# A change to a kernel

A Trainium2 kernel in raw Bass. Each change is traced through the code before it is run; then its result is given, and at the end why.

## The inputs

From the reference program:

~~~python
D_MODEL = 1024
BATCH = 1
SEQ = 256
DEPTH = 2
HEAD_DIM = 64
ROPE_DIM = HEAD_DIM // 4
ROPE_THETA = 500000.0
NORM_EPS = 1e-6
Q_BLOCK = 128
SCALE = HEAD_DIM ** -0.5
NEG = -1e30
FORCE = 1e9
NSA_HEADS = 5
CMP_BLOCK = 32
CMP_STRIDE = 16
CMP_HIDDEN = 128
SLC_BLOCK = 64
SLC_TOPN = 16
WIN = 512
DSA_HEADS = 5
IDX_HEADS = 8
IDX_DIM = 32
IDX_ROPE_DIM = IDX_DIM // 4
DSA_TOPK_MAX = 256
DIL_PAIRS = ((128, 1), (512, 4), (2048, 16))
DIL_HEADS_PER_GROUP = 2
DIL_HEADS = len(DIL_PAIRS) * DIL_HEADS_PER_GROUP
DIL_KEYS = DIL_PAIRS[0][0] // DIL_PAIRS[0][1] + 1
D_MIX = (NSA_HEADS + DSA_HEADS + DIL_HEADS) * HEAD_DIM
D_FF = 2816
CONV_WIDTH = 3
IN_SPLITS = (
    NSA_HEADS * HEAD_DIM,
    HEAD_DIM, HEAD_DIM,
    HEAD_DIM, HEAD_DIM,
    HEAD_DIM, HEAD_DIM,
    3 * NSA_HEADS,
    DSA_HEADS * HEAD_DIM, HEAD_DIM, HEAD_DIM,
    IDX_HEADS * IDX_DIM, IDX_DIM, IDX_HEADS,
    DIL_HEADS * HEAD_DIM, DIL_HEADS * HEAD_DIM, DIL_HEADS * HEAD_DIM,
)
DEPTH_2 = 1
def setup_inputs(seed=0):
    out = dict(first_inputs(seed))
    for name, value in second_inputs(seed + 1).items():
        if name != "x":
            out[name + "_2"] = value
    return out
def setup_inputs(seed=0):
    import zlib
    import numpy as np
    out = dict(_drawn_inputs(seed))
    spreads = {}
    factors = {'cmp_pos': 4.847,
     'conv_b': 3.905,
     'lru_b_a_2': 64.0,
     'lru_b_x_2': 52.181,
     'hgrn_norm_2': 3.982,
     'lru_conv_b_2': 4.097}
    for name, (base, spread) in spreads.items():
        noise = np.random.default_rng([zlib.crc32(name.encode()), seed]).standard_normal(out[name].shape)
        drawn = base * np.exp(spread * noise) if base else spread * noise
        out[name] = jnp.asarray(drawn.astype(out[name].dtype))
    for name, factor in factors.items():
        out[name] = (out[name] * factor).astype(out[name].dtype)
    return out
~~~

## The kernel

This version passes the check below. Parts that the changes do not touch are left out, as marked.

~~~python
from contextlib import ExitStack
from itertools import zip_longest
import numpy as np
import concourse.bass as bass
from concourse import mybir
F32 = mybir.dt.float32
F32R = mybir.dt.float32r
BF16 = mybir.dt.bfloat16
ALU = mybir.AluOpType
ACT = mybir.ActivationFunctionType
AX = mybir.AxisListType
D = 1024
# ... lines 13 to 15 left out
NEG = -1e30
# ... lines 17 to 22 left out
BRANCHES = (3, 1, 0, 2)
# ... lines 24 to 51 left out
def stream_plan():
    plan = []
# ... lines 54 to 68 left out
        for half in range(2):
# ... lines 70 to 84 left out
        self.owner.prev = (self.sem, self.n)
# ... lines 86 to 95 left out
        self.e, self.counting, self.seen, self.prev = e, counting, {}, None
    def wait_ge(self, sem, value):
        if self.seen.get(sem.name, 0) < value:
            self.e.wait_ge(sem, value)
            self.seen[sem.name] = value
# ... lines 101 to 105 left out
def program(nc, wst, prm, msk, prm2, gains, lvl, x, out):
    ctx = ExitStack()
    with ctx:
# ... lines 109 to 112 left out
        plan = stream_plan()
        tile_at = {entry[1:5]: m for m, entry in enumerate(plan)}
# ... lines 115 to 122 left out
        hb2 = sb("hb2", [128, 8, 2, L], F32R)
# ... lines 124 to 130 left out
        rl = sb("rl", [128, 2, 512])
# ... lines 132 to 143 left out
        PB = [ctx.enter_context(nc.psum_tensor(f"pb{i}", [128, 512], F32)) for i in range(8)]
# ... lines 145 to 170 left out
        half = take(8)
# ... lines 172 to 179 left out
        gs = take(32)[:, 0:30].rearrange("p (t g) -> p t g", t=2)
        m8 = take(8)
        hx, h2, h3 = take(32), take(32), take(32)
        h5 = take(80)
        kcm = take(32)
        ce = take(160)
        cev = ce.rearrange("p (t h n) -> p t h n", t=2, h=5)
        cm, cd = take(10), take(10)
        cmv = cm.rearrange("p (t h) -> p t h", t=2)
        cdv = cd.rearrange("p (t h) -> p t h", t=2)
        den, nm, co = take(42), take(42), take(42)
        f6, w6, z4 = take(6), take(6), take(4)
        g0 = gs.rearrange("p t (h b) -> p t h b", b=3)
# ... lines 193 to 213 left out
        spread_r = rl[:, 1, 0:L]
# ... lines 215 to 227 left out
        def signals(owner, names):
            return [Signal(owner, sem(n)) for n in names.split()]
        (warm_mm, half_used, used, turned, mm_qk, mm_idx, mm_cmp, mm_kv, mm_cs, mm_score, mm_pt, mm_val, mm_last, mm_ce,
         mm_small, mm_level, spread) = pe_all = signals(
# ... lines 232 to 244 stand in the diff
        s_xh = [sem("s_x0"), sem("s_x1")]
        s_prm, s_msk, s_out, s_prm2, s_lvl, s_gb = (sem(n) for n in ("s_prm", "s_msk", "s_out", "s_prm2", "s_lvl", "s_gb"))
        def is_raw(m):
            return plan[m][0] == "raw"
        order = [m for m in range(NT) if not is_raw(m)]
        nth = {m: n for n, m in enumerate(order)}
        def landed(m):
            return s_raw[m % RAW], 16 * (m // RAW + 1)
        def on_pool(m):
            _, l, name, j, _, _ = plan[m]
            if l < 2:
# ... lines 256 to 262 stand in the diff
            return nth[m] % SPL
        def slot_before(m):
            return order[nth[m] - SPL] if nth[m] >= SPL else None
# ... lines 266 to 278 left out
        def full(slot, c, scale=1.0):
            return (c, 128, scale, [(slot, 0, 0, 128)])
# ... lines 281 to 299 left out
        SL, WI, DI, DS, NS = "slc", "win", "dil", "dsa", "nsa"
# ... lines 301 to 305 left out
        jobs = {2 * p + i: job for p, pair in enumerate(pairs) for i, job in enumerate(pair)}
        LAST = len(pairs) - 1
        THIRD = 8
        def halves_of(p):
            return [2 * p + i for i in range(len(pairs[p]))]
        def end_of(p):
            return 2 * p + len(pairs[p]) - 1
        def segment(k, h, t):
            if k in (SL, WI):
                return 21 * t + 2 * place[NS][h] + (k == WI), R + h // 2, 64 * (h % 2), C_VW if k == WI else C_VS
# ... lines 316 to 318 left out
        def feature(k, h):
            return {NS: h, DS: 5 + (h - 1) % 5, DI: 10 + h}[k]
        def weights_at(j):
            i = 2 * (j // 2 % 3) + j % 2
            return E[:, i, :] if i < 4 else XN[:, 0, 512 * (i - 4):512 * (i - 4) + 512]
        def turned_at(j):
# ... lines 325 to 330 stand in the diff
        def columns(j):
            return [segment(q, h, jobs[j][1])[0] for q, h in segments(j)]
        OUTB = {(0, 0): 4, (1, 0): 5, (0, 1): 0, (1, 1): 1}
# ... lines 334 to 347 left out
        def last_down(l, t, n):
            m = tile_at[l, "down", LAST_DOWN[l], 0]
            return used[m] if t and n else half_used[m, t, n]
# ... lines 351 to 364 left out
        def tensor_program(e):
# ... lines 366 to 522 left out
                def transposed(first, last):
                    for n in range(first, last + 1):
                        b = PAIRB[n]
                        bank_free(b)
                        for i, (c, w, _, _) in enumerate(turn_pairs[n]):
                            for t in range(2):
                                mm = e.transpose(PB[b][0:w, i * L + t * 128:i * L + t * 128 + 128], P[:, t, c:c + w], ident)
                        mm.then_inc(*mm_qk(l, n))
                        free[b] = qk(l, n)
# ... lines 532 to 603 left out
            def attention(l, transposed, evicted):
# ... lines 605 to 610 left out
                def mask_of(j):
                    k, t, hs = jobs[j]
# ... lines 613 to 618 left out
                def score_products(j):
                    k, t, hs = jobs[j]
# ... lines 621 to 630 left out
                def scores(p):
                    js = halves_of(p)
                    q.wait_ge(s_msk, 16)
                    for j in js:
                        k, t, hs = jobs[j]
                        n, ns = 128 * (t + 1), len(segments(j))
                        kept = [SW] if k == NS else [KB] if k == DS else [KD + h // 2 for h in hs]
# ... lines 638 to 650 left out
                                    mm.then_inc(*mm_score(l, j))
                    for j in js:
                        free[j % 2] = exped[l, j]
# ... lines 654 to 660 stand in the diff
                        mm.then_inc(*mm_pt(l, j))
                        free[b] = pt_done(j)[l, j]
                def value_products(j):
                    k, t, hs = jobs[j]
                    segs = segments(j)
                    for h in hs:
# ... lines 667 to 669 left out
                        ops = [(P[:, kt, segment(s, g, t)[3]:segment(s, g, t)[3] + 64],
                                turned_at(j)[:, 128 * (i * (t + 1) + kt):128 * (i * (t + 1) + kt) + 128])
                               for i, (s, g) in enumerate(segs) if g == h for kt in range(t + 1)]
                        if k == NS:
                            ops.append((vbd[:, h, :], QT[0:80, CT, 128 * t:128 * t + 128]))
                        for i, (vv, pp) in enumerate(ops):
                            yield o, vv, pp, i == 0, i == len(ops) - 1
                def values(p, *banks):
                    js = halves_of(p)
# ... lines 679 to 689 left out
                def hidden_turned():
                    q.wait_ge(*cmp_v[l, "hidden"])
# ... lines 692 to 695 left out
                def keys_and_values():
                    q.wait_ge(*cmp_v[l, "gelu"])
# ... lines 698 to 702 left out
                def compressed_scores():
                    q.wait_ge(*cmp_v[l, "vbd"])
# ... lines 705 to 720 left out
                def last_values():
                    m = tile_at[l, "in", 5, 0]
                    wh, wl = (w[:, 0:512].rearrange("p (k c) -> p k c", k=8) for w in parts(m))
                    weights_ready(m)
                    bank_free(7)
                    o = PB[7][0:64, 0:256]
                    for k in range(8):
                        q.wait_ge(*n1[k])
                        e.matmul(o, wh[:, k, :], hh[:, k, :], start=k == 0, stop=False)
                        e.matmul(o, wh[:, k, :], hl[:, k, :], start=False, stop=False)
                        mm = e.matmul(o, wl[:, k, :], hh[:, k, :], start=False, stop=k == 7)
                    mm.then_inc(*used(m))
                def last_values_turned():
                    q.wait_ge(*last_v[l])
                    for t in range(2):
                        mm = e.transpose(PB[7][:, 256 + 64 * t:320 + 64 * t], rl[0:64, 0, 128 * t:128 * t + 128],
                                         ident[0:64, 0:64])
                    mm.then_inc(*mm_last(l))
                    free[7] = dve[l, "last values"]
# ... lines 740 to 750 left out
                turned(0)
# ... lines 752 to 754 left out
                turned(1)
# ... lines 756 to 763 left out
                turned(2)
                part(3, 1, 0)
                values(1)
                values(2)
                turned(3)
                scores(4)
# ... lines 770 to 776 stand in the diff
                q.wait_ge(*roped_g[l, "qc"])
                transposed(11, 12)
# ... lines 779 to 789 stand in the diff
                out_half(0, 0, 1)
                turned(7)
                out_half(1, 0, 0)
                turned(8)
                q.wait_ge(*dve[l, "last values"])
                values(7, 7)
                turned(9)
# ... lines 797 to 799 left out
                free[4], free[5], free[6], free[7] = (mix_hl[l, b] for b in range(4))
# ... lines 801 to 808 left out
            def second_block():
# ... lines 810 to 812 left out
                tok = [tile_at[2, "tok", 0, k] for k in range(2)]
# ... lines 814 to 830 left out
                def products(i):
                    left = ks if i == 7 else W[i % 2]
                    q.wait_ge(*level_w[i])
# ... lines 834 to 908 left out
                def branch(n, half):
                    m = tile_at[2, "branch", BRANCHES[n], half]
# ... lines 911 to 973 left out
        def scalar_program(e):
# ... lines 975 to 983 left out
            def ahead(*tile):
                split(two_on(*tile))
            def square_half(n, h):
                ss = norm_of[n][:, 0:4]
                for t in range(2):
                    q.wait_ge(*stream_ready(n, t, h))
                    e.activation(squared(n, t, h), X[:, t, 512 * h:512 * h + 512], ACT.Square,
                                 scale=1.0 / 32, accum_out=ss[:, 2 * t + h:2 * t + h + 1]).then_inc(*squares(n, t, h))
            def high_half(n, h, gain):
                q.wait_ge(s_prm, 16)
                for b in (2 * h, 2 * h + 1):
                    q.wait_ge(*turned[n, b])
                    for i in range(2):
                        k = 2 * b + i
                        a = e.activation(hh[:, k, :], PB[TURNB[n[0]][h][b % 2]][:, i * L:i * L + L], ACT.Copy,
                                         scale=gain[:, k:k + 1])
                    a.then_inc(*hh_done(n, b))
            def diagonal(n):
                for t in range(2):
                    q.wait_ge(*powed[n, t])
                    e.activation(PT[:, 0, 128 * t:128 * t + 128], ident, ACT.Copy,
                                 scale=norm_of[n][:, 6 + t:7 + t]).then_inc(*diag(n, t))
            def layer(l):
                def project(b, t, bank):
# ... lines 1008 to 1010 left out
                    e.activation(P[:, t, c0:c0 + w], PB[bank][:, 0:w], ACT.Copy,
                                 scale=norm_of["n1", l][:, 6 + t:7 + t]).then_inc(*proj0(l, b, t))
                def transposed(n):
                    b = PAIRB[n]
                    q.wait_ge(*mm_qk[l, n])
                    for i, (c, w, scale, copies) in enumerate(turn_pairs[n]):
                        for slot, r0, r1, rows in copies:
                            a = e.activation(QT[r1:r1 + rows, slot, :], PB[b][r0:r0 + rows, i * L:i * L + L], ACT.Copy,
                                             scale=scale)
                    a.then_inc(*qk_a(l, n))
                def indexer(t):
                    n = 128 * (t + 1)
                    q.wait_ge(*mm_idx[l, t])
                    for h in range(4):
# ... lines 1025 to 1028 left out
                        e.activation(rl[:, h % 2, 0:2 * n], PB[4 + h][:, 0:2 * n], ACT.Relu,
                                     scale=0.0625).then_inc(*relu(l, t, h))
# ... lines 1031 to 1071 left out
                if l == 0:
                    e.activation(lam6[0], par("lam"), ACT.Abs).then_inc(*act())
                    q.wait_ge(*q.prev)
                    e.activation(lam6[1], lam6[0], ACT.Exp, scale=-1.0).then_inc(*act("lam"))
                for j in range(11):
                    ahead(l, "up", j, 0)
                    for i in range(2):
                        q.wait_ge(*(used if i else half_used)[tile_at[l, "up", j, 0]])
                        if j:
                            q.wait_ge(*ff_conv[l, j - 1])
                        e.activation(ua[:, i, :], PB[i][:, L:2 * L], ACT.Copy).then_inc(*ff_low(l, j, i))
                    ahead(l, "up", 11 + j, 0)
                    if j:
                        q.wait_ge(*gl_done[tile_at[l, "down", j - 1, 0]])
                    q.wait_ge(*ff_sum[l, j, "scaled"])
                    for i in range(2):
                        f = 2 * j + i
                        e.activation(cc[:, i, :], ua[:, i, :], ACT.Identity, scale=cw[:, 3 * f + 2:3 * f + 3],
                                     bias=cbp[:, f:f + 1]).then_inc(*ff_cc(l, j, i))
                    if j:
                        q.wait_ge(*ff_glu[l, j - 1])
                    for i in range(2):
                        q.wait_ge(*(used if i else half_used)[tile_at[l, "up", 11 + j, 0]])
                        e.activation(uu[:, i, :], PB[2 + i][:, L:2 * L], ACT.Copy).then_inc(*ff_low(l, j, 2 + i))
                    if 0 < j < 10:
                        ahead(l, "down", j - 1, 0)
                    q.wait_ge(*ff_conv[l, j])
                    e.activation(th[:, :, :], cc[:, :, :], ACT.Tanh, scale=0.5).then_inc(*ff_tanh(l, j))
                    q.wait_ge(*ff_glu[l, j])
                    if j >= 2:
                        q.wait_ge(*used[tile_at[l, "down", j - 2, 0]])
# ... lines 1103 to 1110 stand in the diff
                        if p >= 3:
                            q.wait_ge(*mm_pt[l, end_of(p - 3)])
                        if k == DI and t == 0:
                            c = segment(k, hs[0], t)[0]
                            e.activation(weights_at(j)[:, 0:3 * n], PB[b][:, 0:3 * n], ACT.Exp, bias=nm[:, c:c + 1],
                                         accum_out=den[:, c:c + 1]).then_inc(*exped(l, j))
                            continue
                        for i, s in enumerate(columns(j)):
# ... lines 1119 to 1124 stand in the diff
                        if pt_done(j) is pt_v:
                            continue
                        q.wait_ge(*mm_pt[l, j])
                        if p >= 2:
                            q.wait_ge(*mm_val[l, p - 2])
                        e.activation(turned_at(j)[:, 0:n], PB[2 + j % 2][:, 0:n], ACT.Copy).then_inc(*pt_a(l, j))
                def shares():
                    for i in range(2):
                        s = segment(DI, i, 1)[0]
                        q.wait_ge(*dve[l, i, "least"])
                        e.activation(f6[:, 3 * i:3 * i + 3], nm[:, s:s + 3], ACT.Exp, scale=-1.0,
                                     bias=z4[:, i:i + 1]).then_inc(*act(l, i, "share"))
                def mixed(b):
                    q.wait_ge(*mm_val[l, 5 if b < 2 else LAST])
                    e.activation(hh[:, 2 * b:2 * b + 2, :], PB[4 + b][:, :].rearrange("p (k q) -> p k q", k=2),
                                 ACT.Copy).then_inc(*mix_hh(l, b))
                ahead(l, "in", 2, 0)
                q.wait_ge(*cmp_v[l, "gelu in"])
# ... lines 1143 to 1180 stand in the diff
                weights(9)
                turned(7)
                turned(8)
                ahead(l, "out", 1, 0)
                turned(9)
                mixed(2)
                mixed(3)
            def post_square(n, t, c, done):
                q.wait_ge(*done(t, c))
                e.activation(E[:, 2 * t + c, :], PB[DOWNB[t, c]][:, :], ACT.Square, scale=1.0 / 32,
                             accum_out=norm_of[n][:, 2 * t + c:2 * t + c + 1]).then_inc(*squares(n, t, c))
            def keep_y(n, src):
                if n >= 2:
                    q.wait_ge(*used[tile_at[2, "branch", BRANCHES[n - 2], 1]])
                e.activation(gh[:, n % 2, :, :], src, ACT.Copy).then_inc(*gh_done("y", n))
            def second_block():
# ... lines 1197 to 1205 left out
                for b in range(4):
                    q.wait_ge(*dve["scaled", b])
                    q.wait_ge(*used[tile_at[2, "tok", 0, b // 2]])
                    e.activation(hh[:, 2 * b:2 * b + 2, :], scaled[:, 2 * b:2 * b + 2, :], ACT.Copy).then_inc(*hh_done("in", b))
                ahead(2, "in", 4, 0)
                for t in range(2):
                    q.wait_ge(*used[tile_at[2, "tok", 0, 1]])
                    e.activation(vt[:, t, :], PB[4 + t][:, 0:256], ACT.Copy, scale=norm_of[n][:, 6 + t:7 + t])
                    q.wait_ge(*dve["half scales"])
                    e.activation(g1[:, t, :], PB[4 + t][:, 256:512], ACT.Tanh,
                                 scale=norm_of[n][:, t:t + 1]).then_inc(*act("tokens", t))
                def scan_branch():
                    ab, l1 = dd
                    q.wait_ge(*used[tile_at[2, "in", 4, 0]])
                    e.activation(ab, halves(6), ACT.Abs).then_inc(*act())
                    q.wait_ge(*q.prev)
                    e.activation(l1, ab, ACT.Exp, scale=-1.0).then_inc(*act())
# ... lines 1223 to 1262 left out
                for f in range(2):
                    a = e.activation(xc[:, f, :], PB[0][:, 256 * f:256 * f + 256], ACT.Identity,
                                     scale=lcw[:, 4 * f + 3:4 * f + 4], bias=lcb[:, f:f + 1])
                a.then_inc(*act("xc"))
                ahead(2, "in", 1, 0)
                q.wait_ge(*used[tile_at[2, "in", 1, 0]])
                e.activation(cc[:, :, :], halves(1), ACT.Copy)
                e.activation(th[:, :, :], halves(1), ACT.Square).then_inc(*act("gelu in"))
                ahead(2, "in", 2, 0)
                q.wait_ge(*dve["gelu in"])
                e.activation(th[:, :, :], th[:, :, :], ACT.Tanh, scale=float(np.sqrt(2.0 / np.pi))).then_inc(*act("gelu"))
                q.wait_ge(*used[tile_at[2, "in", 2, 0]])
                e.activation(xp, halves(2), ACT.Copy).then_inc(*act("pool in"))
# ... lines 1276 to 1284 left out
                e.activation(aa, T_r, ACT.Exp).then_inc(*act("a"))
# ... lines 1286 to 1288 left out
                q.wait_ge(*used[tile_at[2, "in", 8, 0]])
                e.activation(pr, halves(0), ACT.Copy).then_inc(*act("conv in"))
# ... lines 1291 to 1293 left out
                for f in range(2):
                    a = e.activation(cv[:, f, :], pr[:, f, :], ACT.Copy, scale=scw[:, 3 * f + 2:3 * f + 3])
                a.then_inc(*act("conv"))
                q.wait_ge(*dve["lru square"])
                e.activation(xc, xc, ACT.Sqrt, scale=-1.0).then_inc(*act("lru root"))
# ... lines 1299 to 1301 left out
                def merged_high(half):
                    for b in (2 * half, 2 * half + 1):
                        q.wait_ge(*mm_small["merged", b])
                        e.activation(merged_at(b)[0], halves(MERGEB[half][b % 2]), ACT.Copy,
                                     scale=0.5).then_inc(*hh_done("merged", b))
                going = True
                for n, k in enumerate(BRANCHES):
# ... lines 1309 to 1314 stand in the diff
                                q.wait_ge(*mm_small["pool"])
                                q.wait_ge(*dve["pool diff"])
                                for f in range(2):
                                    a = e.activation(s4[:, f, :], PB[6][:, 256 * f:256 * f + 256], ACT.Copy,
                                                     scale=psc[:, f:f + 1])
# ... lines 1320 to 1322 left out
                            if n == 3 and qq == 3:
                                merged_high(0)
                            for t in range(2) if qq % 2 else ():
                                q.wait_ge(*(used if t else half_used)[tile_at[2, "gate", k, qq]])
                                if n >= 2:
                                    q.wait_ge(*(b_used[0, qq // 2, t] if n == 2 else b_used[1, qq // 2, t, "sum"]))
# ... lines 1329 to 1335 stand in the diff
                ahead(2, "out", 0, 0)
                merged_high(1)
                ahead(2, "out", 1, 0)
                ahead(2, "out", 0, 1)
                summed_by = lambda t, n: (used if t else half_used)[tile_at[2, "out", n, 1]]
# ... lines 1341 to 1350 left out
                for j in range(16):
                    ahead(2, "up", j, 0)
                    z = (cc, th)[j % 2][:, :, :]
                    q.wait_ge(*ff_glu[2, j])
                    if j >= 2:
                        q.wait_ge(*used[tile_at[2, "down", j - 2, 0]])
                    e.activation(gh[:, j % 2, :, :], z, ACT.Copy).then_inc(*gh_done(tile_at[2, "down", j, 0]))
# ... lines 1358 to 1366 left out
        def vector_program(e):
            q = VQ
            def split(m):
# ... lines 1370 to 1373 left out
                if slot_before(m) is not None:
                    q.wait_ge(*used[slot_before(m)])
                e.tensor_tensor(wlo[:, split_slot(m), 0:w], raw[:, m % RAW, 0:w], whi[:, split_slot(m), 0:w].bitcast(F32),
                                ALU.subtract).then_inc(*lo_v(m))
            def ahead(*tile):
                split(two_on(*tile))
# ... lines 1380 to 1443 left out
            def layer(l):
# ... lines 1445 to 1450 left out
                def transposed(n):
                    b = PAIRB[n]
                    q.wait_ge(*mm_qk[l, n])
                    for i, (c, w, scale, copies) in enumerate(turn_pairs[n]):
                        for slot, r0, r1, rows in copies:
                            v = e.tensor_scalar(QT[r1:r1 + rows, slot, :], PB[b][r0:r0 + rows, i * L:i * L + L], scale, None,
                                                ALU.mult)
                    v.then_inc(*qk_v(l, n))
# ... lines 1459 to 1476 left out
                def selection(t, first, last):
                    n = 128 * (t + 1)
                    q.wait_ge(*dve[l, t, "indexed"])
                    for _ in range(first, last):
                        q.wait_ge(*q.prev)
                        e.max(m8, sc[:, t, 0:n]).then_inc(*dve())
                        q.wait_ge(*q.prev)
                        e.match_replace(sc[:, t, 0:n], m8, sc[:, t, 0:n], -3e38).then_inc(*dve(l, t, "chosen"))
# ... lines 1485 to 1530 left out
                rope(e, q, rt, dve, roped(l, "ik"), C_IQ, 9, 32, 4, "cosi", "sini")
                q.wait_ge(*roped[l, "ik"])
# ... lines 1533 to 1541 stand in the diff
                    s = QT[64 * c:64 * c + 64, KCV, :]
                    q.wait_ge(*dve[l, "E zero"])
                    q.wait_ge(*qk_v[l, 2])
# ... lines 1545 to 1548 left out
                for c in range(2):
                    o = PT[:, c, 0:256].rearrange("p (j n) -> p j n", j=16)
                    for hf in range(2):
                        sap = E[:, c, 16 * hf:16 * hf + 256].rearrange("p (n j i) -> p i j n", n=16, j=8, i=2)[:, 0, :, :]
                        pos = par(f"pos{l}")[:, 16 * c + 8 * hf:16 * c + 8 * hf + 8].unsqueeze(2).broadcast_to([128, 8, 16])
# ... lines 1554 to 1565 left out
                transposed(6)
                transposed(8)
                q.wait_ge(*mm_cmp[tile_at[l, "c", 1, 0]])
# ... lines 1569 to 1584 stand in the diff
                                    h3[:, 16:32].unsqueeze(1).broadcast_to([128, 5, 16]), 0.5, None, ALU.mult)
                    e.tensor_scalar(h2[:, 0:16], h3[:, 0:16], 0.5, None, ALU.mult).then_inc(*cmp_v(l, "gelu"))
                    e.memset(kcm, 0.0).then_inc(*dve(l, "kcm"))
                def compressed():
# ... lines 1589 to 1593 left out
                    e.tensor_tensor(vbd[:, :, :], PB[4][0:80, 384:448].unsqueeze(1).broadcast_to([80, 5, 64]),
                                    par("blk")[0:80, :].rearrange("p (h d) -> p h d", h=5), ALU.mult).then_inc(*cmp_v(l, "vbd"))
                def compressed_scores():
                    q.wait_ge(*mm_cs[l])
                    e.tensor_tensor(cev, PB[5][:, 0:192].rearrange("p (t h n) -> p t h n", t=2, h=6)[:, :, 0:5, :],
                                    par("cmask").rearrange("p (t n) -> p t n", t=2).unsqueeze(2).broadcast_to([128, 2, 5, 16]),
                                    ALU.add).then_inc(*cmp_v(l, "scores"))
# ... lines 1601 to 1639 stand in the diff
                divided(3)
                selection(0, 3, 8)
                select()
# ... lines 1643 to 1664 stand in the diff
                divided(9)
                turned(8)
                turned(9)
                mixed(2)
                mixed(3)
# ... lines 1670 to 1680 left out
                for j in range(11):
# ... lines 1682 to 1689 left out
                    e.tensor_tensor(ua, ua, spread_r.unsqueeze(1).broadcast_to([128, 2, L]),
                                    ALU.mult).then_inc(*ff_sum(l, j, "scaled"))
                    ahead(l, "up", 11 + j, 0)
                    for i in range(2):
                        f = 2 * j + i
                        ap, c = ua[:, i, :], cc[:, i, :]
                        q.wait_ge(*ff_cc[l, j, i])
# ... lines 1697 to 1699 left out
                        e.scalar_tensor_tensor(c[:, 2:L], ap[:, 0:L - 2], cw[:, 3 * f:3 * f + 1], c[:, 2:L], ALU.mult,
                                               ALU.add).then_inc(*(ff_conv(l, j) if i else dve()))
                    if 0 < j < 10:
                        ahead(l, "down", j - 1, 0)
                    q.wait_ge(*ff_tanh[l, j])
# ... lines 1705 to 1708 left out
                    e.scalar_tensor_tensor(th[:, :, :], th[:, :, :], 0.5, uu, ALU.mult, ALU.mult).then_inc(*ff_glu(l, j))
                    m = tile_at[l, "down", j, 0]
                    q.wait_ge(*gh_done[m])
                    e.tensor_tensor(gl[:, j % 2, :, :], th[:, :, :], gh[:, j % 2, :, :].bitcast(F32),
                                    ALU.subtract).then_inc(*gl_done(m))
# ... lines 1714 to 1720 left out
            def attention(l):
                def highest(p):
                    for j in halves_of(p):
                        k, t, hs = jobs[j]
                        b, n, ns = j % 2, 128 * (t + 1), len(segments(j))
                        q.wait_ge(*mm_score[l, j])
                        if k == DI and t == 0:
                            c = columns(j)[0]
                            e.tensor_reduce(nm[:, c:c + 1], PB[b][:, 0:3 * n], AX.X, ALU.max, negate=True).then_inc(*maxed(l, j))
                            continue
                        at_ = columns(j)
                        e.tensor_reduce(nm[:, at_[0]:at_[-1] + 1], PB[b][:, 0:ns * n].rearrange("p (h n) -> p h n", n=n),
                                        AX.X, ALU.max, negate=True).then_inc(*maxed(l, j))
                def divided(p):
                    for j in halves_of(p):
                        k, t, hs = jobs[j]
                        n = 128 * (t + 1)
# ... lines 1738 to 1752 stand in the diff
                            v = e.tensor_scalar(o, o, co[:, s:s + 1], None, ALU.mult)
                        v.then_inc(*normed(l, j))
                def shares():
# ... lines 1756 to 1759 left out
                    for i in range(2):
# ... lines 1761 to 1764 left out
                        e.tensor_tensor(w6[:, 3 * i:3 * i + 3], f, den[:, s:s + 3], ALU.mult).then_inc(*dve())
# ... lines 1766 to 1768 left out
                        e.reciprocal(z, z).then_inc(*dve())
                        q.wait_ge(*q.prev)
                        for j, c, g in ((2 * THIRD - 2 + i, 0, 0), (2 * THIRD - 2 + i, 1, 1), (2 * THIRD + i, 0, 2)):
                            w = weights_at(j)[:, 256 * c:256 * c + 256]
                            v = e.tensor_scalar(w, w, f[:, g:g + 1], z, ALU.mult, ALU.mult)
                            if g:
                                v.then_inc(*normed(l, j))
                def mixed(b):
                    q.wait_ge(*mix_hh[l, b])
                    o = slice(2 * b, 2 * b + 2)
                    e.tensor_tensor(hl[:, o, :], PB[4 + b][:, :].rearrange("p (k q) -> p k q", k=2),
                                    hh[:, o, :].bitcast(F32), ALU.subtract).then_inc(*mix_hl(l, b))
                def turned(p):
                    for j in halves_of(p):
                        n = len(segments(j)) * (jobs[j][1] + 1) * 128
                        if pt_done(j) is pt_v:
                            q.wait_ge(*mm_pt[l, j])
                            q.wait_ge(*mm_val[l, p - 2])
                            e.tensor_copy(turned_at(j)[:, 0:n], PB[2 + j % 2][:, 0:n]).then_inc(*pt_v(l, j))
                return highest, divided, shares, turned, mixed
            def post_gain(n, t, c, gain_at):
# ... lines 1790 to 1792 left out
                e.tensor_tensor(XN[:, t, cs], PB[DOWNB[t, c]][:, :], gb[:, cs], ALU.mult).then_inc(*b_used(n, t, c))
            def post_add(n, t):
                z = norm_of[n]
                q.wait_ge(*powed[n, t])
                q.wait_ge(*b_used[n, t, 1])
# ... lines 1798 to 1804 left out
            def second_block():
# ... lines 1806 to 1987 left out
                e.scalar_tensor_tensor(th[:, :, :], th[:, :, :], 1.0, cc[:, :, :], ALU.add, ALU.mult).then_inc(*dve("gelu"))
# ... lines 1989 to 2025 left out
                q.wait_ge(*used[tile_at[2, "in", 9, 0]])
# ... lines 2027 to 2044 left out
                def merged_low(half):
                    for b in (2 * half, 2 * half + 1):
                        high, low = merged_at(b)
                        q.wait_ge(*hh_done["merged", b])
                        e.scalar_tensor_tensor(low, halves(MERGEB[half][b % 2]), 0.5, high.bitcast(F32), ALU.mult,
                                               ALU.subtract).then_inc(*b_used("merged", b))
                going = True
                for n, k in enumerate(BRANCHES):
                    for half in range(2):
                        for qq in gates_of(n == 0, half):
                            ahead(2, "gate", k, qq)
                            if going:
                                going = next(deep, "end") != "end"
                            if n == 0 and qq == 0:
                                q.wait_ge(*act["pool out"])
                                keep_y(1, s4)
# ... lines 2061 to 2067 stand in the diff
                            keep_y(2, th[:, :, :])
                        for t in range(2):
                            c = slice(512 * half, 512 * half + 512)
                            q.wait_ge(*(used if t else half_used)[m])
                            q.wait_ge(*gated[n, half, t])
                            gt, ms = GT[:, n % 2, t, c], MT[:, t, c]
                            e.scalar_tensor_tensor(gt if n else ms, gt, 1.0, PB[branch_bank(n, half, t)][:, :], ALU.add,
                                                   ALU.mult).then_inc(*b_used(n, half, t))
# ... lines 2076 to 2081 stand in the diff
                ahead(2, "out", 0, 1)
                q.wait_ge(*dve["final"])
                post_gain("post1", 0, 0, 32)
# ... lines 2085 to 2101 left out
                for j in range(16):
# ... lines 2103 to 2108 left out
                    e.scalar_tensor_tensor(z, z, 0.0, z, ALU.max, ALU.mult).then_inc(*ff_glu(2, j))
                    q.wait_ge(*gh_done[m])
                    e.tensor_tensor(gl[:, j % 2, :, :], z, gh[:, j % 2, :, :].bitcast(F32), ALU.subtract).then_inc(*gl_done(m))
# ... lines 2112 to 2258 left out
def lay_weights(inputs, plan):
# ... lines 2260 to 2265 left out
    mixed = np.r_[0:320, 384:640, 320:384, 640:1024]
# ... lines 2267 to 2295 left out
def lay_params(inputs):
# ... lines 2297 to 2317 left out
    cm = np.where((ends[None, :] <= q[:, None]) & (np.arange(16) < 15)[None, :], 0.0, NEG)
# ... lines 2319 to 2382 left out
~~~

## The check

Each version is built for the chip and then run in the instruction-level simulator with its race detector on. The run must end, and the outputs must be finite and agree with the reference within bounds. A version can fail by a data race, a semaphore race, a deadlock, NaN or inf, wrong values, a read of memory that it has not written, or a refusal by the build. The simulator fills memory that was never written with NaN and refuses most reads of bytes that still belong to an earlier tile.

## Change 1, to the kernel above

~~~diff
--- before.py
+++ after.py
@@ -232,13 +232,13 @@
             TQ, "warm_mm half_used used turned mm_qk mm_idx mm_cmp mm_kv mm_cs mm_score mm_pt mm_val mm_last mm_ce "
                 "mm_small mm_level spread")
         (hi, squares, diag, hh_done, proj0, qk_a, gate_exp, relu, tanh_h, exped, pt_a, last_v, ce_turned, mix_hh, act,
-         ff_low, ff_cc, ff_tanh, gh_done, gated) = act_all = signals(
+         ff_low, ff_cc, ff_tanh, gh_done, gated, normed_a) = act_all = signals(
             SQ, "hi squares diag hh_done proj0 qk_a gate_exp relu tanh_h exped pt_a last_v ce_turned mix_hh act "
-                "ff_low ff_cc ff_tanh gh_done gated")
+                "ff_low ff_cc ff_tanh gh_done gated normed_a")
         (lo_v, x_new, mean_sq, hl_done, proj1, roped, qk_v, zeroed, pos_done, scored, cmp_v, maxed, normed, selected,
-         mix_hl, pt_v, dve, ff_sum, ff_conv, ff_glu, gl_done, level_w, picked, b_used) = dve_all = signals(
+         mix_hl, pt_v, dve, ff_sum, ff_conv, ff_glu, gl_done, level_w, picked, b_used, divisor) = dve_all = signals(
             VQ, "lo_v x_new mean_sq hl_done proj1 roped qk_v zeroed pos_done scored cmp_v maxed normed selected "
-                "mix_hl pt_v dve ff_sum ff_conv ff_glu gl_done level_w picked b_used")
+                "mix_hl pt_v dve ff_sum ff_conv ff_glu gl_done level_w picked b_used divisor")
         lo_g, powed, zero_g, roped_g, ones_set, pool = pool_all = signals(GQ, "lo_g powed zero_g roped_g ones_set pool")
         every = [*pe_all, *act_all, *dve_all, *pool_all]
         s_raw = [sem(f"s_raw{i}") for i in range(RAW)]
@@ -256,7 +256,7 @@
                 return name == "out" or name == "in" and j in (2, 3, 5)
             if name == "gate":
                 return BRANCHES.index(j) < 2 or plan[m][4] % 2 == 0
-            return name == "branch" or name == "out" and plan[m][4] == 0 or name == "tok" and plan[m][4] == 1
+            return name == "branch" or name == "out" and j == 0 or name == "tok" and plan[m][4] == 1
         def lo_of(m):
             return lo_g if on_pool(m) else lo_v
         def split_slot(m):
@@ -325,6 +325,8 @@
             return XN[:, 1, 512 * (j % 2):512 * (j % 2) + 512] if j // 2 % 2 else PT[:, j % 2, :]
         def pt_done(j):
             return pt_v if j > 8 and j % 2 else pt_a
+        def norm_done(j):
+            return normed_a if jobs[j][0] == NS and (j % 2 or len(jobs[j][2]) == 1 and jobs[j][1] == 0) else normed
         def segments(j):
             k, t, hs = jobs[j]
             return [(q, h) for h in hs for q in ((SL, WI) if k == NS else (k,))]
@@ -654,7 +656,7 @@
                 def turned(p):
                     for j in halves_of(p):
                         b, n = 2 + j % 2, len(segments(j)) * (jobs[j][1] + 1) * 128
-                        q.wait_ge(*normed[l, j])
+                        q.wait_ge(*norm_done(j)[l, j])
                         bank_free(b)
                         for c in range(0, n, 128):
                             mm = e.transpose(PB[b][:, c:c + 128], weights_at(j)[:, c:c + 128], ident)
@@ -770,7 +772,6 @@
                 part(3, 1, 1)
                 values(3)
                 scores(5)
-                last_values()
                 turned(4)
                 scores(6)
                 evicted(3)
@@ -779,11 +780,12 @@
                 values(4, 6)
                 turned(5)
                 scores(7)
-                last_values_turned()
                 values(5)
                 turned(6)
                 free[4], free[5] = mix_hl[l, 0], mix_hl[l, 1]
+                last_values()
                 scores(8)
+                last_values_turned()
                 out_half(0, 0, 0)
                 values(6)
                 scores(9)
@@ -1103,8 +1105,8 @@
                     e.activation(gh[:, j % 2, :, :], th[:, :, :], ACT.Copy).then_inc(*gh_done(tile_at[l, "down", j, 0]))
                 ahead(l, "down", 9, 0)
             def attention(l, transposed, project):
-                def weights(p):
-                    for j in halves_of(p):
+                def weights(p, i=None):
+                    for j in halves_of(p) if i is None else halves_of(p)[i:i + 1]:
                         k, t, hs = jobs[j]
                         b, n = j % 2, 128 * (t + 1)
                         q.wait_ge(*maxed[l, j])
@@ -1119,6 +1121,16 @@
                             a = e.activation(weights_at(j)[:, i * n:i * n + n], PB[b][:, i * n:i * n + n], ACT.Exp,
                                              bias=nm[:, s:s + 1], accum_out=den[:, s:s + 1])
                         a.then_inc(*exped(l, j))
+                def divided(p):
+                    for j in halves_of(p):
+                        if norm_done(j) is normed:
+                            continue
+                        n = 128 * (jobs[j][1] + 1)
+                        q.wait_ge(*divisor[l, j])
+                        for i, s in enumerate(columns(j)):
+                            o = weights_at(j)[:, i * n:i * n + n]
+                            a = e.activation(o, o, ACT.Copy, scale=co[:, s:s + 1])
+                        a.then_inc(*normed_a(l, j))
                 def turned(p):
                     for j in halves_of(p):
                         n = len(segments(j)) * (jobs[j][1] + 1) * 128
@@ -1143,38 +1155,43 @@
                 e.activation(h3, h2, ACT.Tanh, scale=float(np.sqrt(2.0 / np.pi))).then_inc(*tanh_h(l))
                 weights(0)
                 ahead(l, "in", 2, 1)
+                divided(0)
                 weights(1)
-                q.wait_ge(*cmp_v[l, "less max"])
-                e.activation(ce, ce, ACT.Exp).then_inc(*act(l, "ce"))
+                q.wait_ge(*cmp_v[l, "below max"])
+                e.activation(ce, ce, ACT.Exp, scale=-1.0).then_inc(*act(l, "ce"))
+                divided(1)
                 project(2, 0, 6)
                 project(2, 1, 7)
                 turned(0)
                 weights(2)
                 ahead(l, "in", 3, 0)
+                divided(2)
                 q.wait_ge(*mm_ce[l])
                 e.activation(QT[0:80, CT, :], PB[5][0:80, 0:256], ACT.Copy).then_inc(*ce_turned(l))
                 turned(1)
                 weights(3)
                 transposed(9)
+                divided(3)
                 turned(2)
                 turned(3)
                 weights(4)
-                ahead(l, "in", 3, 1)
                 project(3, 0, 6)
                 project(3, 1, 7)
-                weights(5)
+                weights(5, 0)
                 turned(4)
+                weights(5, 1)
+                transposed(11)
                 weights(6)
-                ahead(l, "in", 5, 0)
-                q.wait_ge(*used[tile_at[l, "in", 5, 0]])
-                q.wait_ge(*scored[l, 0, 3])
-                e.activation(rl[0:64, 0, 0:256], PB[7][0:64, 0:256], ACT.Copy).then_inc(*last_v(l))
-                transposed(11)
+                ahead(l, "in", 3, 1)
                 turned(5)
                 weights(7)
                 mixed(0)
                 mixed(1)
+                q.wait_ge(*used[tile_at[l, "in", 5, 0]])
+                q.wait_ge(*scored[l, 0, 3])
+                e.activation(rl[0:64, 0, 0:256], PB[7][0:64, 0:256], ACT.Copy).then_inc(*last_v(l))
                 turned(6)
+                ahead(l, "in", 5, 0)
                 weights(8)
                 shares()
                 ahead(l, "out", 0, 0)
@@ -1309,6 +1326,8 @@
                     for half in range(2):
                         for qq in gates_of(n == 0, half):
                             ahead(2, "gate", k, qq)
+                            if n == 0 and qq == 3:
+                                ahead(2, "branch", k, 0)
                             if going:
                                 going = next(deep, "end") != "end"
                             if n == 0 and qq == 0:
@@ -1329,7 +1348,8 @@
                                 e.activation(GT[:, n % 2, t, 512 * (qq // 2):512 * (qq // 2) + 512],
                                              PB[gate_bank(n, qq // 2, t)][:, :], ACT.Tanh,
                                              scale=0.5).then_inc(*gated(n, qq // 2, t))
-                        ahead(2, "branch", k, half)
+                        if n or half:
+                            ahead(2, "branch", k, half)
                         if n == 1 and half:
                             q.wait_ge(*dve["lru out"])
                             keep_y(2, th[:, :, :])
@@ -1533,9 +1553,7 @@
                 rope(e, q, rt, dve, roped(l, "kb"), C_KB, 1, 64, 8, "cosh", "sinh")
                 ahead(l, "in", 1, 0)
                 q.wait_ge(*gate_exp[l])
-                e.tensor_scalar(gs, gs, 1.0, None, ALU.add).then_inc(*dve())
-                q.wait_ge(*q.prev)
-                e.reciprocal(gs, gs).then_inc(*dve(l, "gates"))
+                e.tensor_scalar(gs, gs, 1.0, None, ALU.add).then_inc(*dve(l, "gates"))
                 e.memset(E[:, 0:2, 0:272], 0.0).then_inc(*dve(l, "E zero"))
                 transposed(2)
                 for c in range(2):
@@ -1569,16 +1587,16 @@
                 e.tensor_copy(hidden, PB[4][:, 0:256]).then_inc(*cmp_v(l, "hidden"))
                 selection(1, 0, 2)
                 def gelu_in():
+                    hp = PB[4][:, 256:288]
                     q.wait_ge(*mm_kv[l, "hidden"])
-                    e.tensor_copy(hx, PB[4][:, 256:288]).then_inc(*cmp_v(l, "hx"))
+                    e.tensor_copy(hx, hp).then_inc(*cmp_v(l, "hx"))
                     q.wait_ge(*q.prev)
-                    e.tensor_tensor(h2, hx, hx, ALU.mult).then_inc(*dve())
+                    e.scalar_tensor_tensor(h2, hp, 0.044715, hx, ALU.mult, ALU.mult).then_inc(*dve())
                     q.wait_ge(*q.prev)
-                    e.tensor_scalar(h2, h2, 0.044715, 1.0, ALU.mult, ALU.add).then_inc(*dve())
-                    q.wait_ge(*q.prev)
-                    e.tensor_tensor(h2, h2, hx, ALU.mult).then_inc(*cmp_v(l, "gelu in"))
+                    e.scalar_tensor_tensor(h2, h2, 1.0, hp, ALU.add, ALU.mult).then_inc(*cmp_v(l, "gelu in"))
                 def gelu():
                     q.wait_ge(*tanh_h[l])
+                    q.wait_ge(*cmp_v[l, "hx"])
                     e.scalar_tensor_tensor(h3, h3, 1.0, hx, ALU.add, ALU.mult).then_inc(*dve())
                     q.wait_ge(*q.prev)
                     e.tensor_scalar(h5.rearrange("p (h n) -> p h n", h=5),
@@ -1601,39 +1619,36 @@
                     q.wait_ge(*q.prev)
                     e.tensor_reduce(cmv, cev, AX.X, ALU.max).then_inc(*dve())
                     q.wait_ge(*q.prev)
-                    e.tensor_scalar(cm, cm, -1e29, None, ALU.max).then_inc(*dve())
-                    q.wait_ge(*q.prev)
-                    e.tensor_tensor(cev, cev, cmv.unsqueeze(3).broadcast_to([128, 2, 5, 16]),
-                                    ALU.subtract).then_inc(*cmp_v(l, "less max"))
+                    e.scalar_tensor_tensor(cev, cmv.unsqueeze(3).broadcast_to([128, 2, 5, 16]), -1e29, cev, ALU.max,
+                                           ALU.subtract).then_inc(*cmp_v(l, "below max"))
                 def compressed_softmax():
                     q.wait_ge(*act[l, "ce"])
                     e.tensor_reduce(cdv, cev, AX.X, ALU.add).then_inc(*dve())
                     q.wait_ge(*q.prev)
-                    e.tensor_scalar(cd, cd, 1e-30, None, ALU.max).then_inc(*dve())
+                    q.wait_ge(*dve[l, "gates"])
+                    e.scalar_tensor_tensor(cdv, cdv, 1e-30, g0[:, :, :, 0], ALU.max, ALU.mult).then_inc(*dve())
                     q.wait_ge(*q.prev)
                     e.reciprocal(cd, cd).then_inc(*dve())
-                    q.wait_ge(*q.prev)
-                    q.wait_ge(*dve[l, "gates"])
-                    e.tensor_tensor(cdv, cdv, g0[:, :, :, 0], ALU.mult).then_inc(*dve())
                     q.wait_ge(*q.prev)
                     e.tensor_tensor(cev, cev, cdv.unsqueeze(3).broadcast_to([128, 2, 5, 16]),
                                     ALU.mult).then_inc(*cmp_v(l, "softmax"))
                 highest, divided, shares, turned, mixed = attention(l)
                 gelu_in()
+                selection(1, 2, 3)
                 highest(0)
                 gelu()
-                selection(1, 2, 3)
+                selection(1, 3, 4)
                 compressed()
                 divided(0)
-                selection(1, 3, 4)
                 highest(1)
                 compressed_scores()
+                divided(1)
                 selection(1, 4, 6)
-                divided(1)
                 compressed_softmax()
                 highest(2)
-                selection(1, 6, 8)
+                selection(1, 6, 7)
                 divided(2)
+                selection(1, 7, 8)
                 highest(3)
                 selection(0, 0, 3)
                 transposed(10)
@@ -1643,22 +1658,22 @@
                 highest(4)
                 divided(4)
                 highest(5)
+                turned(4)
                 divided(5)
-                turned(4)
+                transposed(12)
                 highest(6)
                 divided(6)
-                transposed(12)
                 turned(5)
                 highest(7)
+                mixed(0)
+                mixed(1)
+                highest(8)
                 c0, w = BLOCKS[5]
                 q.wait_ge(*mm_last[l])
                 for t in range(2):
                     v = e.tensor_scalar(P[:, t, c0:c0 + w], PB[7][:, 256 + 64 * t:320 + 64 * t],
                                         norm_of[n1][:, 6 + t:7 + t], None, ALU.mult)
                 v.then_inc(*dve(l, "last values"))
-                mixed(0)
-                mixed(1)
-                highest(8)
                 shares()
                 highest(9)
                 turned(7)
@@ -1738,15 +1753,19 @@
                         at_ = columns(j)
                         if k == DI:
                             at_ = at_[0:1]
-                        cv_ = co[:, at_[0]:at_[-1] + 1]
+                        cv_, dv_ = co[:, at_[0]:at_[-1] + 1], den[:, at_[0]:at_[-1] + 1]
                         q.wait_ge(*exped[l, j])
-                        e.reciprocal(cv_, den[:, at_[0]:at_[-1] + 1]).then_inc(*dve())
+                        if k == NS:
+                            q.wait_ge(*dve[l, "gates"])
+                            e.tensor_tensor(cv_.rearrange("p (h b) -> p h b", b=2), dv_.rearrange("p (h b) -> p h b", b=2),
+                                            g0[:, t, hs[0]:hs[-1] + 1:2, 1:3], ALU.mult).then_inc(*dve())
+                            q.wait_ge(*q.prev)
+                            e.reciprocal(cv_, cv_).then_inc(*divisor(l, j))
+                            if norm_done(j) is normed_a:
+                                continue
+                        else:
+                            e.reciprocal(cv_, dv_).then_inc(*dve())
                         q.wait_ge(*q.prev)
-                        if k == NS:
-                            cw_ = cv_.rearrange("p (h b) -> p h b", b=2)
-                            q.wait_ge(*dve[l, "gates"])
-                            e.tensor_tensor(cw_, cw_, g0[:, t, hs[0]:hs[-1] + 1:2, 1:3], ALU.mult).then_inc(*dve())
-                            q.wait_ge(*q.prev)
                         w = 3 * n if k == DI else n
                         for i, s in enumerate(at_):
                             o = weights_at(j)[:, i * w:i * w + w]
@@ -2061,7 +2080,8 @@
                         if n == 3 and half:
                             merged_low(0)
                         m = tile_at[2, "branch", k, half]
-                        ahead(2, "branch", k, half)
+                        if n < 3 or not half:
+                            ahead(2, "branch", k, half)
                         if n == 1 and half:
                             q.wait_ge(*dve["lru"])
                             e.scalar_tensor_tensor(th[:, :, :], th[:, :, :], 0.5, T_r, ALU.mult, ALU.mult).then_inc(*dve("lru out"))
@@ -2076,6 +2096,7 @@
                             if n:
                                 q.wait_ge(*q.prev)
                                 e.tensor_tensor(ms, ms, gt, ALU.add).then_inc(*b_used(n, half, t, "sum"))
+                ahead(2, "branch", BRANCHES[3], 1)
                 ahead(2, "out", 0, 0)
                 merged_low(1)
                 ahead(2, "out", 1, 0)
~~~

### Trace

1. Hunks in order.
- Signals: adds `normed_a` on ACT and `divisor` on DVE.
- `on_pool`: second-block "out" tiles go to Pool by `j == 0`, not by `plan[m][4] == 0`.
- `norm_done(j)` is added; PE `turned` waits on it.
- PE: `last_values` moves to after `turned(6)`, `last_values_turned` to after `scores(8)`.
- ACT: `weights(p, i)`; a new `divided` over E/XN weights and `co`; `ce` Exp takes scale -1; weights, `ahead`, `transposed(11)` and `last_v` are reordered.
- ACT second block: the first branch's `ahead` moves into gate 3.
- DVE: `gs` keeps 1+exp; gelu reads PB[4][:,256:288] three times; compressed softmax is refused into fewer operations; selection, `turned(4)`, `transposed(12)`, `mixed` and last values are reordered.
- DVE `divided`: multiplies by the gate before the reciprocal. DVE second block: `ahead(branch, 3, 1)` moves after the loop.

2. Gate algebra. Before, gs = 1/(1+e) and co = (1/den)·gs. Now gs = 1+e, and `cv_ = dv_ * g0` followed by `reciprocal(cv_, cv_)` gives 1/(den(1+e)), the same number. For cd, `(cdv max 1e-30) * g0` then reciprocal gives gate/max(cd,1e-30). A row with every block masked has ce zero, so its product stays zero. The printed uses of g0 are both converted. The values agree.

3. Compressed maximum. The operation computes `(cmv max -1e29) - cev`. For cev = -1e30 in a masked row this is 9e29, and ACT's scale -1 gives exp(-9e29) = 0. For an ordinary entry it is max minus score, negated inside Exp. The old name "less max" is replaced by "below max" at both its producer and ACT's wait. Closed by `scale=-1.0`.

4. Gelu. h2 = 0.044715·hp·hx, then `(h2 + 1) * hp`, which is x + 0.044715x³ as before. Each instruction has one PSUM input, which the Trainium skill's PSUM page allows. Could PE rewrite bank 4 after "hx", while hp is still read? `keys_and_values` waits for `cmp_v[l, "gelu"]`, which follows tanh and therefore "gelu in". `hidden_turned` comes before the data. No printed PE write to bank 4 lies between them. The added wait on "hx" covers DVE's later read of hx.

5. ACT `divided`. Who writes `co` and the weights first? DVE waits `exped[l, j]`, writes co, and signals `divisor(l, j)` on the reciprocal itself. ACT waits divisor, so its own Exp writes are complete through DVE's wait. The in-place Copy takes a [128,1] scale, legal on ScalarE. The last activation signals `normed_a`, and in-order ACT execution covers the earlier segment. PE waits `norm_done(j)`. DVE either continues without touching the weights or normalises them with `normed`; exactly one engine does each job.

6. Does any NS job lie outside ACT's divided(0..3)? A 512-column bank holds one head's two segments at t=1 (5 jobs) or two heads at t=0 (3 jobs, matching the stride-2 head slice): 8 jobs, four pairs. The pairs table is left out, but this count fits pairs 0 to 3 exactly.

7. Cycle test, first pairs. ACT: weights(0), divided(0), weights(1), wait "below max", Exp, divided(1). DVE: highest(0), gelu, compressed, divided(0), highest(1), compressed_scores, divided(1), compressed_softmax. DVE divided(1) waits exped of pair 1, which ACT gives before the "below max" wait. DVE softmax waits ce, which ACT gives before divided(1). For pair 2, DVE gives divisor before anything that needs `mm_ce`. For pair 3, DVE passes transposed(10) first; PE's 9 and 10 come before turned(2), because everything from turned(2) to turned(3) is printed. No cycle.

8. Middle pairs. PE: scores(5), turned(4), scores(6), evicted(3), transposed(11,12). ACT weights(5,0), ahead of turned(4) and weights(5,1), frees bank 0 for scores(6); transposed(11) then becomes possible before weights(6). DVE highest(5) precedes turned(4), whose j=9 transpose needs divided(4), done earlier. divided(5) waits for j=11's exp, which needs only PE turned(4). DVE transposed(12) follows and then highest(6) serves weights(6). Closed by PE's order, scores(6) before transposed(11,12).

9. Is ACT's delayed `ahead(l, "in", 3, 1)` dangerous? It now follows transposed(11), which depends on Pool's "qc". If Pool waits for that tile's high part before producing "qc", a ring closes: Pool, ACT, PE, Pool. Pool's order is left out, and so are `two_on` and SPL. The printed lines show no such wait; the question stays open.

10. Last values. PE: values(5), turned(6), last_values, scores(8), last_values_turned. ACT: weights(7), mixed(0), mixed(1), then `used` of in 5 and last_v, then turned(6). mixed(0) waits mm_val 5, before last_values. DVE highest(8) precedes `mm_last`, as PE's scores(8) precedes last_values_turned. PE waits "last values" before `values(7, 7)`, so P and bank 7 are ordered. Only values(7, 7) declares bank 7, and `bank_free(7)` guards last_values. ACT's turned(6) waits for PE turned(6), already issued. The ring does not form.

11. Second block. ACT splits the first branch's follow-on inside gate 3 and skips it at n=0, half=0, so each split occurs once if `gates_of(True, 0)` includes 3. That function and the bank map are left out; its first argument suggests that all four gates come first.
DVE moves the branch(3,1) follow-on past the last sum and before `ahead(2, "out", 0, 0)`, keeping its split order. Because tile ownership is by j, out (1,0) and (1,1) come to DVE if out tiles follow one another as the `ahead` calls do. merged_low(0) is issued at n=3 half=1, before these waits, and merged_low(1) before `ahead(out, 1, 0)`. Nothing printed makes PE's earlier tile wait on a later DVE one. `lo_of` follows the same predicate.

12. Weighing. Arithmetic, operand legality and signals close. The riskiest new access is ACT's in-place scaling of weights shared with DVE and PE, closed by `q.wait_ge(*divisor[l, j])` and PE's `q.wait_ge(*norm_done(j)[l, j])`. The remaining risk is a deadlock through the unprinted Pool order or gate banks, possible but not shown. A pass is forecast.

Verdict before the run: it passes the check (chance of passing: 70 in 100).

### Result

The version failed with a data race.

~~~text
RaceCondition: Single-core race (core 0)
WRITE(hb2) without proper synchronization with prior op READ(hb2) which is PE instruction #505, but this WRITE is only synchronized with PE instructions through #500.
Prior Instruction I-669 :  PE Matmult out=[dt.float32@pb7_set:[[512, 64], [1, 256]]] in=[dt.float32r@hb2_set:[[4096, 128], [1, 256]], dt.float32r@wlo_set+2048:[[6144, 128], [1, 64]]] start_tensor_calc=False stop_tensor_calc=False tile_size=(128, 64) tile_position=(0, 0) 
Current Instruction I-6441 : ACT Activation wait:S[mm_val]>=6 out=[dt.float32r@hb2_set:[[4096, 128], [512, 2], [1, 256]]] in=[dt.float32@pb4_set:[[512, 128], [1, 512]], 0, 1, 0] func=ActivationFunctionType.Copy  update:S[mix_hh]++1
~~~

## Trying a fix

ACT activation I-6441, `mixed(0)`, writes `hb2` behind only `mm_val` >= 6, which covers PE through #500. PE #505, I-669, is a `last_values()` matmul into `pb7` that reads `hb2` with `wlo`. `hh` and `hl` likely are the two halves of `hb2`. The change moved `last_values()` from before `turned(4)` to after `values(5)` and `turned(6)`. The wait on `mm_val[l, 5]` in `mixed` therefore no longer covers it, while ACT calls `mixed(0)` and `mixed(1)` before its wait on `used` of "in" 5. Both can overwrite `hh` under PE, and DVE's `mixed`, behind `mix_hh`, can overwrite `hl`. A repair must order all four writes after the last of these matmuls that reads what they overwrite. Moving ACT's existing wait and copy in front of `mixed(0)` covers them and leaves the new PE order alone.

~~~diff
--- before.py
+++ after.py
@@ -1186,9 +1186,9 @@
                 turned(5)
                 weights(7)
-                mixed(0)
-                mixed(1)
                 q.wait_ge(*used[tile_at[l, "in", 5, 0]])
                 q.wait_ge(*scored[l, 0, 3])
                 e.activation(rl[0:64, 0, 0:256], PB[7][0:64, 0:256], ACT.Copy).then_inc(*last_v(l))
+                mixed(0)
+                mixed(1)
                 turned(6)
                 ahead(l, "in", 5, 0)
~~~

`used` of "in" 5 is raised on the final matmul of `last_values()`, so ACT's writes follow every read, and DVE's follow through `mix_hh`. PE's `turned(6)` needs DVE's `divided(6)` and both engines' `turned(5)`, all ahead of the `mixed` calls, so no ring forms there. Left over are unprinted Pool order, bank maps and the rearranged second block, where a second fault could have been hidden. A pass is more likely than not. Chance of passing: 77 in 100.

The patched version passed the check.

The run confirms that the race is gone and that no other fault showed in this check; the patched version was not run on a chip. The patch cures the fault and keeps the change's PE order. It gives up the overlap of ACT's `mixed(0)` and `mixed(1)` with `last_values()`, and puts the copy out of bank 7 ahead of both. By the code, `last_values()` before `values(5)` on PE would also put its reads behind `mm_val[l, 5]`.

## Why change 1 failed

The rule is a write-after-read rule: the next writer of a buffer must be ordered after its last read. Between engines that takes a wait, by the writer or earlier on its queue, for a signal given at or after that read, directly or through another engine. PE and ACT run in parallel, and the Trainium skill's overview calls unsynchronised access to one memory a real hazard.

Before the change, PE issued `last_values()` ahead of `values(5)`, and ACT passed `used` of "in" 5 ahead of `mixed`. By the code either order alone protects `hh`, because PE matmuls complete in program order; the change took both away. On a chip, an early `mixed` would feed mixed attention values into the last value projection; how often it would win was not run.

The trace in hindsight. Step 10 went wrong. It listed "values(5), turned(6), last_values" and noted that "mixed(0) waits mm_val 5, before last_values", yet used that only to rule out a ring. It checked P and bank 7 and never asked which SBUF operands the moved block reads. The printed `hh[:, k, :]` and `hl[:, k, :]` in `last_values`, set beside ACT `mixed`'s output `hh[:, 2 * b:2 * b + 2, :]`, would have shown the pair.

Step 12 then said that "signals close", which was false: no signal ordered ACT's `mixed` after the reads of `last_values()`. It called the weight scaling the riskiest access and a deadlock the remaining risk, though the reordered readers of `hh` were the exposed place, and its forecast of a pass was wrong. The patched version keeps the weight scaling, the place of `ahead(l, "in", 3, 1)` after `transposed(11)` and the second-block edits, so the deadlock left open in steps 9 and 12 does not occur there in the simulator.

To carry over. When a block moves later on its queue, list every buffer it reads and check that each next writer is still ordered after those reads, by its own wait, by an earlier wait on its queue or through another engine. A wait on another block's signal no longer protects them by itself once that signal is given before the reads.
